# Modulated transformer block: latent attention, gated linear attention, convolutional gated MLP

A Trainium2 kernel in Tile, and a series of changes to it. Each change is traced through the code, then its result is given.

The kernel takes 512 latent tokens and 256 context tokens through one block: modulated normalisation, eight attention heads in the e1 pool, four gated linear attention heads in egl, a gated merge and output projection in emg, and a feed-forward part with a nine-tap convolution in eff. Most large matmuls split each fp32 operand into a high and a low F32R tile, and `mm3` sums three products in PSUM. The vectors of the second normalisation and the gate `gt1` are computed in pieces between other work: `mod_part` forms 256 partial columns on the Vector engine in an "mp" tile, and `mod_fin` or `mod_bcast` sums them over partitions with a matmul by ones into `modsh2`, `modsc2` or `gt1`. Most weights arrive by DMA from the sync queue into "raw" or "s4" tiles. The generated semaphores follow the recorded reads and writes of each tile, and each tag's fixed number of slots limits how far work runs ahead.

## The inputs

The reference program's inputs, by name, type and shape:

~~~text
x: float32 [1, 512, 1024]
c: float32 [1, 1024]
ctx: float32 [1, 256, 1024]
c_ctx: float32 [1024]
w_ada: float32 [1, 1024, 6144]
b_ada: float32 [1, 6144]
norm1_g: float32 [1, 1024]
w_in: float32 [1, 1024, 4800]
q_norm_g: float32 [1, 384]
w_uq: float32 [1, 384, 768]
kv_norm_g: float32 [1, 256]
w_ukv: float32 [1, 256, 1024]
gla_w_decay: float32 [1, 2, 16, 512]
gla_b_decay: float32 [1, 2, 512]
gla_norm_g: float32 [1, 128]
w_br_mla: float32 [1, 512, 1024]
w_br_gla: float32 [1, 512, 1024]
w_out: float32 [1, 1024, 1024]
norm2_g: float32 [1, 1024]
w_up: float32 [1, 1024, 5632]
conv_w: float32 [1, 3, 3, 2816]
conv_b: float32 [1, 2816]
w_down: float32 [1, 2816, 1024]
final_g: float32 [1024]
~~~

## The kernel

This version passes the check below. Parts that the changes do not touch are left out, as marked.

~~~python
from contextlib import ExitStack
import numpy as np
import concourse.bass as bass
import concourse.tile as tile
from concourse import mybir
from concourse._compat import with_exitstack
F32 = mybir.dt.float32
F32R = mybir.dt.float32r
I32 = mybir.dt.int32
AF = mybir.ActivationFunctionType
ALU = mybir.AluOpType
AX = mybir.AxisListType
T = 512
C = 256
D = 1024
KT = 8
NH = 8
GH = 4
FF = 2816
NF = FF // 128
EPS = 1e-6
ATT_SCALE = 96.0 ** -0.5
GQ_SCALE = 128.0 ** -0.5
CQ, CKV, CKR, CGQ, CGK, CGV, CGR, CLOW, CGA, CGB = (
    0, 384, 640, 672, 1184, 1696, 2208, 2720, 2752, 3776)
ROWS = [("c", 8), ("c_ctx", 8), ("norm1_g", 8), ("b_ada", 48), ("q_norm_g", 3), ("kv_norm_g", 2),
# ... lines 27 to 32 left out
NROWS = _r
# ... lines 34 to 58 left out
NCONST = 128 * 2 + 64 + 2
@with_exitstack
def block_kernel(ctx: ExitStack, tc: tile.TileContext, p, out):
    nc = tc.nc
    V, A, G, PE, SY = nc.vector, nc.scalar, nc.gpsimd, nc.tensor, nc.sync
    cnt = [0]
    def tl(pool, shape, dt, tag, bufs=None):
        cnt[0] += 1
        kw = {} if bufs is None else {"bufs": bufs}
        return pool.tile(shape, dt, name=f"{tag}_{cnt[0]}", tag=tag, **kw)
    cpool = ctx.enter_context(tc.tile_pool(name="cpool", bufs=1))
    small = ctx.enter_context(tc.tile_pool(name="small", bufs=2))
    s4 = ctx.enter_context(tc.tile_pool(name="s4", bufs=30))
    st = ctx.enter_context(tc.tile_pool(name="st", bufs=4))
    psp = ctx.enter_context(tc.tile_pool(name="psp", bufs=4, space=bass.MemoryType.PSUM))
    A.preload_act_table_set("natural_log_exp_and_others")
    def pb():
        return tl(psp, [128, 512], F32, "pb", 4)
    def p2():
        return tl(psp, [128, 1024], F32, "p2", 2)
    def S4(shape, dt=F32R):
        return tl(s4, shape, dt, "s4")
    def S4f():
        return S4([128, 1024], F32)
    def sm(n, tag, bufs=2):
        return tl(small, [128, n], F32, tag, bufs)
    def raw_tile():
        return tl(st, [128, 1024], F32, "raw", 3)
    def whl():
        return tl(st, [128, 1024], F32R, "whi", 4), tl(st, [128, 1024], F32R, "wlo", 4)
    def f(ap):
        return ap.bitcast(F32)
    def tt(eng, out_, a, b, op):
        return eng.tensor_tensor(out=out_, in0=a, in1=b, op=op)
    def sub(eng, out_, a, b):
        eng.tensor_tensor(out=out_, in0=a, in1=b, op=ALU.subtract)
    def split(hi, lo, src, eng=None):
        A.copy(hi, src)
        sub(eng or G, lo, src, f(hi))
    def mm3(o, sh, sl, mh, ml, first, last):
        PE.matmul(o, lhsT=sh, rhs=mh, start=first, stop=False)
        PE.matmul(o, lhsT=sh, rhs=ml, start=False, stop=False)
        PE.matmul(o, lhsT=sl, rhs=mh, start=False, stop=last)
    def mm(o, a, b, first=True, last=True):
        PE.matmul(o, lhsT=a, rhs=b, start=first, stop=last)
    def k3(t_, k, n):
        return t_[:, 0:k * n].rearrange("p (k n) -> p k n", k=k)
    def grp(ap, a):
        return ap.rearrange("p (a b) -> p a b", a=a)
    def rep(ap, a):
        return ap.rearrange("p (a b) -> p a b", a=1).broadcast_to([ap.shape[0], a, ap.shape[1]])
    def each(ap, n):
        return ap.rearrange("p (a b) -> p a b", b=1).broadcast_to([ap.shape[0], ap.shape[1], n])
    def rstd(ss, n, inv_n):
        v, r, t = sm(n, f"rv{n}"), sm(n, f"rr{n}"), sm(n, f"rt{n}")
        V.tensor_scalar(out=v, in0=ss, scalar1=inv_n, scalar2=EPS, op0=ALU.mult, op1=ALU.add)
        V.tensor_scalar(out=r.bitcast(I32), in0=v.bitcast(I32), scalar1=-0.5, scalar2=1597463007.0,
                        op0=ALU.mult, op1=ALU.add)
        V.tensor_scalar(out=v, in0=v, scalar1=-0.5, scalar2=None, op0=ALU.mult)
        for _ in range(3):
            if n == 1:
                V.tensor_scalar(out=t, in0=r, scalar1=r, scalar2=v, op0=ALU.mult, op1=ALU.mult)
                V.tensor_scalar(out=r, in0=t, scalar1=1.5, scalar2=r, op0=ALU.add, op1=ALU.mult)
            else:
                tt(V, t, r, r, ALU.mult)
                tt(V, t, t, v, ALU.mult)
                V.scalar_tensor_tensor(out=r, in0=t, scalar=1.5, in1=r, op0=ALU.add, op1=ALU.mult)
        return r
    def rstd_exp(ss, n, inv_n):
        v, r, t = sm(n, f"rv{n}"), sm(n, f"rr{n}"), sm(n, f"rt{n}")
        V.tensor_scalar(out=v, in0=ss, scalar1=-0.5 * inv_n, scalar2=-0.5 * EPS, op0=ALU.mult, op1=ALU.add)
        A.activation(r, v, AF.Ln, scale=-2.0)
        A.activation(r, r, AF.Exp, scale=-0.5)
        if n == 1:
            V.tensor_scalar(out=t, in0=r, scalar1=r, scalar2=v, op0=ALU.mult, op1=ALU.mult)
            V.tensor_scalar(out=r, in0=t, scalar1=1.5, scalar2=r, op0=ALU.add, op1=ALU.mult)
        else:
            tt(V, t, r, r, ALU.mult)
            tt(V, t, t, v, ALU.mult)
            V.scalar_tensor_tensor(out=r, in0=t, scalar=1.5, in1=r, op0=ALU.add, op1=ALU.mult)
        return r
    def view(name):
        return p[name][0].rearrange("(k p) n -> p k n", p=128)
    w_in, w_ada, w_uq, w_ukv = view("w_in"), view("w_ada"), view("w_uq"), view("w_ukv")
    w_brm, w_brg, w_out, w_up, w_down = (view("w_br_mla"), view("w_br_gla"), view("w_out"), view("w_up"),
                                         view("w_down"))
    def load_cols(w, c0, n=128, k0=0, k1=KT):
        r = raw_tile()
        SY.dma_start(out=k3(r, k1 - k0, n), in_=w[:, k0:k1, c0:c0 + n])
        return r
    def split_w(r, n=1024, eng=None):
        h, l = whl()
        split(h[:, 0:n], l[:, 0:n], r[:, 0:n], eng)
        return h, l
    cst = tl(cpool, [128, NCONST], F32, "cst")
    pcol = tl(cpool, [128, 128], F32, "pcol")
    cwT = tl(cpool, [128, 198], F32, "cwT")
    ident = cst[:, 0:128]
    twice_diag = cst[:, 128:256]
    below = cst[:, 256:320]
    sel = cst[:, 320:322]
    ones = tl(cpool, [128, 1], F32, "ones")
    V.memset(ones, 1.0)
    csilu = tl(cpool, [128, KT], F32, "csilu")
    modsh2 = tl(cpool, [128, 8], F32, "modsh2")
    modsc2 = tl(cpool, [128, 8], F32, "modsc2")
    b1sc = tl(cpool, [128, 8], F32, "b1sc")
    b2sc = tl(cpool, [128, 8], F32, "b2sc")
    def cols(name, j, n):
        return pcol[:, ROW0[name] + j:ROW0[name] + j + n]
    def col(name, j):
        return cols(name, j, 1)
    def mod_part(c0, acc, tile_):
        for k0 in (0, 4):
            r3 = k3(tile_(), 4, 256)
            SY.dma_start(out=r3, in_=w_ada[:, k0:k0 + 4, c0:c0 + 256])
            for k in range(4):
                c_ = csilu[:, k0 + k:k0 + k + 1]
                if k0 + k == 0:
                    V.tensor_scalar(out=acc, in0=r3[:, k, :], scalar1=c_, scalar2=None, op0=ALU.mult)
                else:
                    V.scalar_tensor_tensor(out=acc, in0=r3[:, k, :], scalar=c_, in1=acc, op0=ALU.mult, op1=ALU.add)
        return acc
    def mod_small(acc, dst, add_cols, mul_cols):
        ps = pb()
        for i in range(2):
            mm(ps[:, i:i + 1], acc[:, i * 128:(i + 1) * 128], ones[:, 0:1])
        tt(V, dst, ps[:, 0:2], add_cols, ALU.add)
        if mul_cols is not None:
            tt(V, dst, dst, mul_cols, ALU.mult)
    def mod_fin(j, acc):
        j2 = 2 * (j % 4)
        if j < 4:
            mod_small(acc, modsh2[:, j2:j2 + 2], cols("b_ada", 24 + j2, 2), None)
        else:
            mod_small(acc, modsc2[:, j2:j2 + 2], b2sc[:, j2:j2 + 2], cols("norm2_g", j2, 2))
    def mp_tile():
        return sm(256, "mp", 2)
    def mod_norm2(j, tile_):
        return mod_part(3072 + j * 256, mp_tile(), tile_)
    def mod_bcast(acc, dst):
        ps = pb()
        mm(ps[:, 0:256], ones.broadcast_to([128, 128]), acc)
        tt(V, dst, dst, ps[:, 0:256], ALU.add)
    hTh = [S4([128, 2, 512]) for _ in range(4)]
    hTl = [S4([128, 2, 512]) for _ in range(4)]
    cTh, cTl = [], []
    def lat(kt, a=0, n=512):
        return hTh[kt // 2][:, kt % 2, a:a + n], hTl[kt // 2][:, kt % 2, a:a + n]
    def cxt(kt, a=0, n=256):
        return cTh[kt // 4][:, kt % 4, a:a + n], cTl[kt // 4][:, kt % 4, a:a + n]
    def tok(kt, t):
        return lat(kt, t * 128, 128) if t < 4 else cxt(kt, (t - 4) * 128, 128)
    def proj(w, ps, tokens=lat, n=512):
        wh, wl = k3(w[0], 8, 128), k3(w[1], 8, 128)
        for k in range(KT):
            h_, l_ = tokens(k)
            mm3(ps[:, 0:n], wh[:, k, :], wl[:, k, :], h_, l_, k == 0, k == 7)
    LF = S4([128, 1024])
    lfs = LF[:, 0:768]
    WD = S4([128, 1024])
    wst, smask = WD[:, 0:512], f(WD)[:, 512:1024]
    oT = [None] * 4
    cstat = grp(S4f()[:, 0:256], KT)
    with tc.tile_pool(name="e1", bufs=1) as e1:
        def EK(n=768, dt=F32):
            return tl(e1, [128, n], dt, "kT", 4)
        def EP():
            return tl(e1, [128, 768], F32, "P", 4)
        qtab = tl(e1, [128, 512], F32, "qtab")
        X0 = tl(e1, [128, 512], F32, "X", 1)
        pk, pk2, pw = X0[:, 0:128], X0[:, 128:256], grp(X0[:, 256:512], 2)
        ktab = tl(e1, [128, 512], F32, "pl", 2)
        V.memset(cstat, 0.0)
        G.memset(f(WD), 0.0)
        def load_rows(eng, name, k):
            src = p[name]
            if name == "c_ctx":
                src = src.rearrange("(a b) -> a b", b=128)
            elif name == "gla_b_decay":
                src = src[0].rearrange("x (a b) -> (x a) b", b=128)
            else:
                src = src.rearrange("x (a b) -> (x a) b", b=128)
            r0 = ROW0[name]
            eng.dma_start(out=pk[r0:r0 + k, :] if r0 < NROW1 else pk2[r0 - NROW1:r0 - NROW1 + k, :], in_=src)
        last = [None]
        def in_turn(out_, in_):
            if last[0] is None:
                last[0] = SY.dma_start(out=out_, in_=in_)
            else:
                with tc.issue_after(last[0].ins):
                    last[0] = SY.dma_start(out=out_, in_=in_)
        def load_ada(j):
            a_, b_ = S4([128, 8, 128], F32), k3(raw_tile(), 8, 128)
            in_turn(a_, w_ada[:, :, j * 128:j * 128 + 128])
            in_turn(b_, w_ada[:, :, 1024 + j * 128:1024 + j * 128 + 128])
            return a_, b_
        kvw = [[S4([128, 4, 256]) for _ in range(2)] for _ in range(2)]
        def load_w(j):
            r = EK()
            in_turn(r[:, 0:640], w_in[:, j, CQ:CQ + 640])
            split(kvw[j // 4][0][:, j % 4, :], kvw[j // 4][1][:, j % 4, :], r[:, 384:640])
            return split_w(r, 384)
        def load_x(t):
            x_t = S4([128, 1024], F32)
            src = p["x"][0, t * 128:(t + 1) * 128, :] if t < 4 else p["ctx"][0, (t - 4) * 128:(t - 3) * 128, :]
            in_turn(x_t, src)
            return x_t
        for i_, (name, k) in enumerate(ROWS):
            load_rows((A if i_ < 4 else G), name, k)
        SY.dma_start(out=cst, in_=p["consts"][:, 0:NCONST])
        xs = [load_x(t) for t in range(2)]
        junk = tl(e1, [128, 1024], mybir.dt.bfloat16, "ph", 2)
        def normalise(t0, n):
            ss = sm(n, f"ssx{n}")
            for t in range(n):
                A.activation(junk, xs[t0 + t], AF.Square, accum_out=ss[:, t:t + 1])
            r_ = rstd_exp(ss, n, 1.0 / D)
            with tc.issue_after(stat.ins):
                for t in range(n):
                    V.tensor_scalar(out=xs[t0 + t], in0=xs[t0 + t], scalar1=r_[:, t:t + 1], scalar2=None, op0=ALU.mult)
        ps0 = pb()
        PE.transpose(ps0[:, 0:16], pk[0:16, :], ident[0:16, 0:16])
        cc = pcol[:, 0:16]
        V.tensor_copy(cc, ps0[:, 0:16])
        se, sc_ = sm(16, "se", 1), sm(16, "sc_", 1)
        A.activation(se, cc, AF.Exp, scale=-1.0)
        V.tensor_scalar(out=se, in0=se, scalar1=1.0, scalar2=None, op0=ALU.add)
        V.reciprocal(sc_, se)
        tt(V, csilu, cc[:, 0:8], sc_[:, 0:8], ALU.mult)
        V.tensor_copy(cstat[:, :, 0], csilu)
        stat = tt(V, cstat[:, :, 1], cc[:, 8:16], sc_[:, 8:16], ALU.mult)
        ps0 = pb()
        PE.transpose(ps0[:, 0:NROW1], pk[0:NROW1, :], ident[0:NROW1, 0:NROW1])
        V.tensor_copy(pcol[:, 16:NROW1], ps0[:, 16:NROW1])
        for dst, j in ((b1sc, 8), (b2sc, 32)):
            V.tensor_scalar(out=dst, in0=pcol[:, ROW0["b_ada"] + j:ROW0["b_ada"] + j + 8], scalar1=1.0, scalar2=None,
                            op0=ALU.add)
        shc, scc = tl(small, [128, 8, 2], F32, "shc", 1), tl(small, [128, 8, 2], F32, "scc", 1)
        def modulation(j, ada):
            mp = pb()
            for i in range(2):
                for rnd in range(2):
                    for g in range(4):
                        kt = 2 * g + rnd
                        mm(mp[32 * g:32 * g + 32, 128 * i:128 * i + 128], cstat[:, kt, :], ada[i][:, kt, :], rnd == 0,
                           rnd == 1)
            rows = EP()[:, 0:256]
            V.tensor_copy(rows, mp[:, 0:256])
            mm(mp[:, 256:258], rows[:, 0:128], sel)
            mm(mp[:, 258:260], rows[:, 128:256], sel)
            V.tensor_scalar(out=shc[:, j, :], in0=mp[:, 256:258], scalar1=col("b_ada", j), scalar2=None, op0=ALU.add)
            V.tensor_scalar(out=scc[:, j, :], in0=mp[:, 258:260], scalar1=b1sc[:, j:j + 1], scalar2=col("norm1_g", j),
                            op0=ALU.add, op1=ALU.mult)
        def modulated(j, ctx_, t0=0, n=None):
            n = n or (2 if ctx_ else 4)
            tp = pb()
            for t in range(n):
                PE.transpose(tp[:, t * 128:(t + 1) * 128], xs[4 * ctx_ + t0 + t][:, j * 128:(j + 1) * 128], ident)
            ht = EP()
            A.activation(ht[:, 0:128 * n], tp[:, 0:128 * n], AF.Identity, scale=scc[:, j, ctx_:ctx_ + 1],
                         bias=shc[:, j, ctx_:ctx_ + 1])
            h_, l_ = cxt(j) if ctx_ else lat(j, t0 * 128, n * 128)
            V.tensor_copy(h_, ht[:, 0:128 * n])
            sub(G if ctx_ else V, l_, ht[:, 0:128 * n], f(h_))
        def load_misc():
            r = raw_tile()
            r3 = k3(r, 8, 64)
            SY.dma_start(out=r3[:, :, 0:32], in_=w_in[:, :, CKR:CKR + 32])
            SY.dma_start(out=r3[:, :, 32:64], in_=w_in[:, :, CLOW:CLOW + 32])
            mh, ml_ = S4([128, 8, 128]), S4([128, 8, 128])
            src = k3(raw_tile(), 8, 128)
            V.tensor_copy(src[:, :, 0:32], r3[:, :, 0:32])
            sw_o = src[:, :, 32:64].rearrange("p k (a s d) -> p k a s d", a=2, s=2)
# ... lines 333 to 340 left out
        def decay_weights():
            r = raw_tile()
            for d in range(2):
                SY.dma_start(out=r[64 * d:64 * d + 16, 0:512], in_=p["gla_w_decay"][0, d])
            wd2 = S4([128, 2, 512])
            for d in range(2):
                rw = slice(64 * d, 64 * d + 16)
                split(wd2[rw, 0, :], wd2[rw, 1, :], r[rw, 0:512], V)
            for d in range(2):
                rw = slice(64 * d, 64 * d + 16)
                for n in range(3):
                    SY.dma_start(out=f(wst)[64 * d + 16 * n:64 * d + 16 * n + 16, :], in_=f(wd2)[rw, n % 2, :])
# ... lines 353 to 362 left out
        def kv_w(j, k):
            return [kvw[j // 4][i][:, j % 4, k * 128:(k + 1) * 128] for i in range(2)]
        def latents(j, a, b):
            h_, l_ = lat(j, a, b - a)
            f_, l8 = j == 0 and a == 0, j == 7
            for k in range(2):
                mm3(kb_[k][:, a:b], *kv_w(j, k), h_, l_, f_, l8)
            for k in range(3):
                ws = slice(k * 128, (k + 1) * 128)
                mm3(qb_[k][:, a:b], wj[j][0][:, ws], wj[j][1][:, ws], h_, l_, f_, l8)
# ... lines 373 to 376 left out
        for j in range(8):
# ... lines 378 to 410 left out
            if j >= 1:
                latents(j, 0, 512)
        def spread(ps, r_, n):
            for t in range(n):
                mm(ps[:, t * 128:(t + 1) * 128], r_[:, t:t + 1].broadcast_to([128, 128]), ident)
        def squares(banks, n):
            sq = [EK() for _ in banks]
            for i, (s_, b_) in enumerate(zip(sq, banks)):
                A.activation(s_[:, 0:128 * n], b_, AF.Square)
                if i:
                    tt(V, sq[0][:, 0:128 * n], sq[0][:, 0:128 * n], s_[:, 0:128 * n], ALU.add)
            return sq[0]
        def factors(sq, n, width):
            ss = pb()
            for t in range(n):
                mm(ss[:, t:t + 1], sq[:, t * 128:(t + 1) * 128], ones[:, 0:1])
            return rstd_exp(ss[:, 0:n], n, 1.0 / width)
        kvLh, kvLl, kvC = S4([128, 2, 512]), S4([128, 2, 512]), S4([128, 4, 256])
        def kvl(k, t=None):
            if t is None:
                return (kvLh[:, k, :], kvLl[:, k, :]), (kvC[:, k, :], kvC[:, 2 + k, :])
            if t < 4:
                return kvLh[:, k, t * 128:(t + 1) * 128], kvLl[:, k, t * 128:(t + 1) * 128]
            a = (t - 4) * 128
            return kvC[:, k, a:a + 128], kvC[:, 2 + k, a:a + 128]
        def kv_norm(banks, rk, n, i):
            rp = pb()
            spread(rp, rk, n)
            rb = EP()
            A.copy(rb[:, 0:128 * n], rp[:, 0:128 * n])
            for k in range(2):
                kn = EP()
                V.scalar_tensor_tensor(out=kn[:, 0:128 * n], in0=banks[k], scalar=col("kv_norm_g", k),
                                       in1=rb[:, 0:128 * n], op0=ALU.mult, op1=ALU.mult)
                split(*kvl(k)[i], kn[:, 0:128 * n], V)
        mps = [None, None]
        def misc(i):
            mps[i] = pb()
            tokens, n = ((lat, 512), (cxt, 256))[i]
            for k in range(KT):
                h_, l_ = tokens(k)
                mm3(mps[i][:, 0:n], mwh[:, k, :], mwl[:, k, :], h_, l_, k == 0, k == 7)
            for d in range(2):
                src = mps[i][64 + 32 * d:96 + 32 * d, 0:n]
                hi = lfs[64 * d:64 * d + 32, 512 * i:512 * i + n]
                A.copy(hi, src)
                sub(V, lfs[64 * d + 32:64 * d + 64, 512 * i:512 * i + n], src, f(hi))
        VV = [S4([128, 1024]) for _ in range(6)]
# ... lines 459 to 485 left out
        def prep_q(h):
            qp = pb()
            for k in range(3):
                mm3(qp, wqh[k][:, h, :], wql[k][:, h, :], qch[k], qcl[k], k == 0, k == 2)
            X = tl(e1, [128, 512], F32, "X", 1)
            tt(V, X, qp, qtab, ALU.mult)
            q2 = S4([128, 2, 512])
            V.tensor_copy(q2[:, 0, :], X)
            sub(V, q2[:, 1, :], X, f(q2[:, 0, :]))
            return q2
# ... lines 496 to 507 left out
        def values(t):
            ps = pb()
            for k in range(2):
                sh, sl = kvl(k, t)
                mm3(ps, sh, sl, wvh[:, k * 512:(k + 1) * 512], wvl[:, k * 512:(k + 1) * 512], k == 0, k == 1)
            v4 = VV[t].rearrange("p (r b d) -> p r b d", r=4, b=4)
            p4 = ps.rearrange("p (r i d) -> p r i d", r=4, i=2)
            A.copy(v4[:, :, 0::3, :], p4)
            sub(V, v4[:, :, 1:3, :], p4, f(v4[:, :, 0::3, :]))
# ... lines 517 to 558 left out
        def softmax(h, q2):
            i = h % 2
            P = []
            for n in range(4):
                cs = slice(n * 128, (n + 1) * 128)
                sp = p2()
                for (a, b) in ((0, 512), (512, 768)):
                    mm3(sp[:, a:b], q2[:, 0, cs], q2[:, 1, cs], kTh[i][:, a:b], kTl[i][:, a:b], True, True)
                mx, rs = sm(1, "mx", 4), sm(1, "rs", 4)
                V.tensor_reduce(out=mx, in_=sp[:, 0:768], op=ALU.max, axis=AX.X, negate=True)
                pt = EP()
                A.activation(pt, sp[:, 0:768], AF.Exp, bias=mx, accum_out=rs)
                V.reciprocal(rs, rs)
                G.tensor_scalar(out=pt, in0=pt, scalar1=rs, scalar2=1.0, op0=ALU.mult, op1=ALU.mult)
                P.append(pt)
            return P
        def heads_out(h, po):
            i, pr = h % 2, h // 2
            if i == 0:
                oT[pr] = S4([128, 2, 512])
            rw, ro = slice(64 * i, 64 * i + 64), slice(64 - 64 * i, 128 - 64 * i)
            hi, lo = oT[pr][rw, 0, :], oT[pr][rw, 1, :]
            A.copy(hi, po[rw, :])
            rest = tl(e1, [128, 512], F32, "pl", 2)
            A.copy(rest[rw, :], po[ro, :])
            sub(V, lo, po[rw, :], f(hi))
            tt(G, lo, f(lo), rest[rw, :], ALU.add)
        pend = [None]
        def attend(h, P):
            i, pr = h % 2, h // 2
            po = pb()
            vs = slice(h * 128, (h + 1) * 128)
            for half in range(2):
                for kk in range(3):
                    tp = pb()
                    for m in range(2):
                        for n in range(2):
                            PE.transpose(tp[:, m * 256 + n * 128:m * 256 + (n + 1) * 128],
                                         P[2 * half + n][:, (2 * kk + m) * 128:(2 * kk + m + 1) * 128], ident)
                    ph, pl = tl(e1, [128, 512], F32R, "ph", 2), tl(e1, [128, 512], F32R, "pl", 2)
                    c_ = A.copy(ph, tp)
                    if half == 0 and kk == 1 and pend[0] is not None:
                        with tc.issue_after(c_.ins):
                            heads_out(*pend[0])
                    sub(V, pl, tp, f(ph))
                    for m in range(2):
                        kt = 2 * kk + m
                        for x in (ph, pl):
                            mm(po[:, half * 256:(half + 1) * 256], VV[kt][:, vs], x[:, m * 256:(m + 1) * 256],
                               kt == 0 and x is ph, kt == 5 and x is pl)
                    if (h, half, kk) in between:
                        gla_v(0, between.index((h, half, kk)))
            pend[0] = (h, po)
        glav, wv = [], [None, None]
        between = [(5, 1, 2), (6, 0, 2), (6, 1, 2), (7, 0, 1), (7, 0, 2), (7, 1, 0)]
        def gla_v_weights(half):
            wv[half] = []
            for k0 in (0, 4):
                r = raw_tile()
                SY.dma_start(out=k3(r, 4, 256), in_=w_in[:, k0:k0 + 4, CGV + half * 256:CGV + half * 256 + 256])
                h_, l_ = split_w(r)
                for k in range(4):
                    wv[half].append((k3(h_, 4, 256)[:, k, :], k3(l_, 4, 256)[:, k, :]))
        def gla_v(half, t):
            if half == 0 and t % 2 == 0:
                glav.append(S4([128, 2, 512], F32))
            ps = pb()
            for k in range(KT):
                sh, sl = tok(k, t)
                mm3(ps[:, 0:256], sh, sl, *wv[half][k], k == 0, k == 7)
            A.copy(glav[t // 2][:, t % 2, half * 256:half * 256 + 256], ps[:, 0:256])
        for h in range(NH):
            P = softmax(h, q2s[h])
            if h == 0:
                for t in range(2, 6):
                    values(t)
                q2s.append(prep_q(1))
            if h + 1 < NH:
                prep_k(h + 1)
            if h + 2 < NH:
                q2s.append(prep_q(h + 2))
            if h == 5:
                gla_v_weights(0)
            attend(h, P)
            if h == 6:
                parts = [mod_norm2(0, S4f)]
            elif h == 7:
                parts.append(mod_norm2(1, S4f))
        heads_out(*pend[0])
        gla_v_weights(1)
        for t in range(6):
            gla_v(1, t)
            if t in (1, 3):
                mod_fin(t // 2, parts[t // 2])
                parts.append(mod_norm2(t // 2 + 2, S4f))
    def sigmoid(dst, ps):
        A.activation(dst, ps, AF.Exp, scale=-1.0)
        A.activation(dst, dst, AF.Ln, bias=1.0)
        A.activation(dst, dst, AF.Exp, scale=-1.0)
    yT = [None] * GH
    m1 = [None] * 4
    gt1 = S4([128, 1024], F32)
    G.dma_start(out=gt1, in_=p["b_ada"][0:1, 2048:3072].broadcast_to([128, 1024]))
    with tc.tile_pool(name="egl", bufs=1) as eg:
        G.memset(smask, 1.0)
        G.memset(grp(smask, 4)[:, :, 0:1], 0.0)
        one_c = ones[:, 0:1].broadcast_to([128, 256])
        def E2(tag, n, bufs):
            return tl(eg, [128, 2, n], F32, tag, bufs)
        def w2():
            return tl(eg, [128, 512], F32, "w2", 2)
        def proj_kq(h):
            wk = split_w(load_cols(w_in, CGK + h * 128))
            kp = p2()
            proj(wk, kp)
            proj(wk, kp[:, 512:768], cxt, 256)
            gk = tl(eg, [128, 768], F32, "gk", 1)
            A.copy(gk, kp[:, 0:768])
            wq = split_w(load_cols(w_in, CGQ + h * 128))
            qp = pb()
            proj(wq, qp)
            gq = tl(eg, [128, 512], F32, "gq", 1)
            A.activation(gq, qp, AF.Copy, scale=GQ_SCALE)
            return gk, gq
        def decay(h):
            zp, zc = p2(), [pb(), pb()]
            T1, T2, C1, C2 = E2("T1", 512, 2), E2("T2", 512, 2), E2("C1", 256, 1), E2("C2", 256, 1)
            for d in range(2):
                rw = slice(64 * d, 64 * d + 64)
                wd = wst[rw, h * 128:(h + 1) * 128]
                mm(zp[:, d * 512:(d + 1) * 512], wd, lfs[rw, 0:512])
                mm(zc[d][:, 0:256], wd, lfs[rw, 512:768])
            z2 = (zp[:, 0:512], zp[:, 512:1024])
            c2 = (zc[0][:, 0:256], zc[1][:, 0:256])
# ... lines 693 to 705 left out
            for d, (mi, la, tot) in enumerate(((63, 127, 255), (64, 0, 0))):
                B4 = grp(T1[:, d, :], 4)
                V.tensor_copy(ml[:, 0, 4 * d:4 * d + 4], B4[:, :, mi])
                V.tensor_copy(ml[:, 1, 4 * d:4 * d + 4], B4[:, :, la])
                sub(V, grp(T2[:, d, :], 4), B4, B4[:, :, mi:mi + 1].broadcast_to([128, 4, 128]))
                V.tensor_scalar(out=C2[:, d, :], in0=C1[:, d, :], scalar1=C1[:, d, tot:tot + 1], scalar2=-1.0,
                                op0=ALU.subtract, op1=ALU.mult)
# ... lines 713 to 718 left out
        def g8(t_):
            return t_.rearrange("p d (a b) -> p (d a) b", a=4)
        def apply(kq, dec):
            gk, gq = kq
            T1, T2, C1, C2, ml = dec
            Qp, Qi = S4([128, 2, 512], F32), S4([128, 2, 512], F32)
            tt(G, C1, rep(gk[:, 512:768], 2), C1, ALU.mult)
            tt(V, Qp, rep(gq, 2), T1, ALU.mult)
            tt(V, T2, rep(gk[:, 0:512], 2), T2, ALU.mult)
            tt(V, g8(T1), g8(T2), each(ml[:, 2, :], 128), ALU.mult)
            tt(V, g8(Qi), g8(Qp), each(ml[:, 0, :], 128), ALU.mult)
            return Qp, Qi
        ORDER = ([0, 1, 2, 3], [3, 2, 1, 0])
        def vh(h, t):
            return glav[t // 2][:, t % 2, h * 128:(h + 1) * 128]
        def to_tokens(dec):
            T1, T2, C1, C2, ml = dec
            tp, tc_ = p2(), pb()
            for d in range(2):
                for t in range(2):
                    PE.transpose(tc_[:, d * 256 + t * 128:d * 256 + (t + 1) * 128], C1[:, d, t * 128:(t + 1) * 128], ident)
            V.tensor_copy(C2, grp(tc_, 2))
            for d in range(2):
                for t in ORDER[d][:3]:
                    PE.transpose(tp[:, d * 512 + t * 128:d * 512 + (t + 1) * 128], T1[:, d, t * 128:(t + 1) * 128], ident)
            A.copy(T1[:, 0, 0:384], tp[:, 0:384])
            A.copy(T1[:, 1, 128:512], tp[:, 640:1024])
        def states(h, dec):
            T1, T2, C1, C2, ml = dec
            up = p2()
            St = tl(eg, [128, 2, 4, 128], F32, "S", 1)
            for d in range(2):
                for t in range(2):
                    mm(up[:, d * 512:d * 512 + 128], C2[:, d, t * 128:(t + 1) * 128], vh(h, 4 + t), t == 0, t == 1)
                for n in range(3):
                    t = ORDER[d][n]
                    mm(up[:, d * 512 + (n + 1) * 128:d * 512 + (n + 2) * 128], T1[:, d, t * 128:(t + 1) * 128], vh(h, t))
            for d in range(2):
                A.copy(St[:, d, ORDER[d][0], :], up[:, d * 512:d * 512 + 128])
            for n in range(3):
                for d in range(2):
                    t, t_ = ORDER[d][n], ORDER[d][n + 1]
                    V.scalar_tensor_tensor(out=St[:, d, t_, :], in0=St[:, d, t, :], scalar=ml[:, 1, 4 * d + t:4 * d + t + 1],
                                           in1=up[:, d * 512 + (n + 1) * 128:d * 512 + (n + 2) * 128],
                                           op0=ALU.mult, op1=ALU.add)
            return St
        def output(h, dec, Q, St):
            K = dec[1]
# ... lines 767 to 769 left out
            for t in range(4):
                c0, c1 = slice(t * 128, t * 128 + 64), slice(t * 128 + 64, t * 128 + 128)
                cs = slice(t * 128, t * 128 + 128)
                mm(xp[:, c0], K[:, 1, cs], Qp[:, 1, c0])
                mm(xp[0:64, c1], K[:, 0, c0], Qp[:, 0, c1])
                mm(xp[64:128, c1], K[:, 1, c1], Qp[:, 1, c1])
                ys = slice(t * 64, t * 64 + 64)
                mm(yp[0:64, ys], K[:, 0, c0], Qp[:, 0, c0])
                mm(yp[64:128, ys], K[:, 0, c1], Qp[:, 0, c1])
            Am = w2()
            tt(V, grp(Am, 4), grp(xp, 4), rep(twice_diag, 4), ALU.mult)
            for hf in range(2):
                rw = slice(64 * hf, 64 * hf + 64)
                V.copy_predicated(grp(Am, 4)[rw, :, rw], below.bitcast(I32).rearrange("p (a b) -> p a b", a=1)[rw]
                                  .broadcast_to([64, 4, 64]), grp(yp[rw, :], 4))
            op = pb()
            for t in range(4):
                cs = slice(t * 128, (t + 1) * 128)
                mm(op[:, cs], Qi[:, 0, cs], St[:, 0, t, :], True, False)
                mm(op[:, cs], Qi[:, 1, cs], St[:, 1, t, :], False, False)
                mm(op[:, cs], Am[:, cs], vh(h, t), False, True)
            on = w2()
            A.activation(on, op, AF.Square)
            so = sm(4, "so")
            V.tensor_reduce(out=so, in_=grp(on, 4), op=ALU.add, axis=AX.X)
            ro = rstd_exp(so, 4, 1.0 / 128)
            tt(V, grp(on, 4), grp(op, 4), each(ro, 128), ALU.mult)
            return on
        def gate(h):
            wr = split_w(load_cols(w_in, CGR + h * 128))
            rp = pb()
            proj(wr, rp)
            gr = tl(eg, [128, 512], F32, "gr", 1)
            sigmoid(gr, rp)
            tt(V, gr, rp, gr, ALU.mult)
            return gr
        def gate_out(h, on, gr):
            tp = pb()
            for t in range(4):
                cs = slice(t * 128, (t + 1) * 128)
                PE.transpose(tp[:, cs], on[:, cs], ident)
            V.scalar_tensor_tensor(out=gr, in0=tp, scalar=col("gla_norm_g", 0), in1=gr, op0=ALU.mult, op1=ALU.mult)
            yT[h] = S4([128, 2, 512])
            split(yT[h][:, 0, :], yT[h][:, 1, :], gr, V)
        def merge_mla(j):
            wga = split_w(load_cols(w_in, CGA + j * 128))
            ga = pb()
            proj(wga, ga)
            sg = tl(eg, [128, 512], F32, "sg", 1)
            sigmoid(sg, ga)
            wbm = split_w(load_cols(w_brm, j * 128, k1=4), 512)
            bm = pb()
            for k in range(4):
                mm3(bm, k3(wbm[0], 4, 128)[:, k, :], k3(wbm[1], 4, 128)[:, k, :], oT[k][:, 0, :], oT[k][:, 1, :], k == 0,
                    k == 3)
            if j % 2 == 0:
                m1[j // 2] = S4([128, 2, 512], F32)
            tt(V, m1[j // 2][:, j % 2, :], bm, sg, ALU.mult)
        dec = decay(0)
        kq = proj_kq(0)
        Q = apply(kq, dec)
        gr = gate(0)
        mod_fin(2, parts[2])
        mod_fin(3, parts[3])
        to_tokens(dec)
        for h in range(GH):
            St = states(h, dec)
            on = output(h, dec, Q, St)
            part = mod_part(2048 + h * 256, mp_tile(), S4f)
            if h + 1 < GH:
                dec = decay(h + 1)
                merge_mla(2 * h)
                kq = proj_kq(h + 1)
            else:
                merge_mla(2 * h)
                merge_mla(2 * h + 1)
            gate_out(h, on, gr)
            if h + 1 < GH:
                Q = apply(kq, dec)
                gr = gate(h + 1)
                to_tokens(dec)
                mod_bcast(part, gt1[:, h * 256:(h + 1) * 256])
                part = mod_norm2(4 + h, S4f)
                merge_mla(2 * h + 1)
                mod_fin(4 + h, part)
    emf = ctx.enter_context(tc.tile_pool(name="emf", bufs=1))
    x2 = [tl(emf, [128, 1024], F32, f"x2{t}") for t in range(4)]
    for t in range(4):
        SY.dma_start(out=x2[t], in_=p["x"][0, t * 128:(t + 1) * 128, :])
    mg = [None] * 8
    wo = []
    def load_wo(k):
        r = raw_tile()
        SY.dma_start(out=r, in_=w_out[:, k, :])
        h_, l_ = S4([128, 1024]), S4([128, 1024])
        split(h_, l_, r, V if k in (5, 7) else G)
        wo.append((h_, l_))
    def up_weights(i):
        return split_w(load_cols(w_up, FF + i * 128)), split_w(load_cols(w_up, i * 128))
    def up_mm(w, ps, a, b):
        for w_, p_ in zip(w, ps):
            wh, wl = k3(w_[0], 8, 128), k3(w_[1], 8, 128)
            for k in range(KT):
                mm3(p_[:, a:b], wh[:, k, :], wl[:, k, :], h2h[k // 2][:, k % 2, a:b], h2l[k // 2][:, k % 2, a:b],
                    k == 0, k == 7)
    with tc.tile_pool(name="emg", bufs=1) as em_:
        def merge_weights(j):
            return (split_w(load_cols(w_in, CGB + j * 128)), split_w(load_cols(w_brg, j * 128, k1=4), 512))
        ahead = merge_weights(0)
        for j in range(8):
            wgb, wbg = ahead
            gb = pb()
            proj(wgb, gb)
            if j + 1 < 8:
                ahead = merge_weights(j + 1)
            bg = pb()
            for k in range(4):
                mm3(bg, k3(wbg[0], 4, 128)[:, k, :], k3(wbg[1], 4, 128)[:, k, :], yT[k][:, 0, :], yT[k][:, 1, :], k == 0,
                    k == 3)
            sg = tl(em_, [128, 512], F32, "sg", 2)
            sigmoid(sg, gb)
            tt(V, sg, bg, sg, ALU.mult)
            tt(V, sg, sg, m1[j // 2][:, j % 2, :], ALU.add)
            mg[j] = S4([128, 2, 512])
            split(mg[j][:, 0, :], mg[j][:, 1, :], sg, V)
            if j in (1, 2, 3, 5):
                load_wo(len(wo))
            if j == 0:
                mod_bcast(part, gt1[:, 768:1024])
                part = mod_norm2(7, lambda: tl(em_, [128, 1024], F32, "xn", 2))
            elif j == 2:
                mod_fin(7, part)
        for k in range(4, 8):
            load_wo(k)
        h2h = [S4([128, 2, 512]) for _ in range(4)]
        h2l = [S4([128, 2, 512]) for _ in range(4)]
        def w_out_norm(t):
            cs = slice(t * 128, (t + 1) * 128)
            mp = p2()
            for k in range(8):
                for half in range(2):
                    hs = slice(half * 512, (half + 1) * 512)
                    mm3(mp[:, hs], mg[k][:, 0, cs], mg[k][:, 1, cs], wo[k][0][:, hs], wo[k][1][:, hs], k == 0, k == 7)
            xn = tl(em_, [128, 1024], F32, "xn", 2)
            for half in range(2):
                hs = slice(half * 512, (half + 1) * 512)
                tt(V, xn[:, hs], mp[:, hs], gt1[:, hs], ALU.mult)
                tt(V, x2[t][:, hs], x2[t][:, hs], xn[:, hs], ALU.add)
            s2 = sm(1, "s2")
            A.activation(xn, x2[t], AF.Square, accum_out=s2)
            r2 = rstd_exp(s2, 1, 1.0 / D)
            V.tensor_scalar(out=xn, in0=x2[t], scalar1=r2, scalar2=None, op0=ALU.mult)
            return xn
        def transposed(t, xn):
            cs = slice(t * 128, (t + 1) * 128)
            for kk in range(2):
                tp = pb()
                for k in range(4):
                    PE.transpose(tp[:, k * 128:(k + 1) * 128], xn[:, (4 * kk + k) * 128:(4 * kk + k + 1) * 128], ident)
                ht = tl(em_, [128, 4, 128], F32, "ht2", 2)
                for k in range(4):
                    kt = 4 * kk + k
                    V.tensor_scalar(out=ht[:, k, :], in0=tp[:, k * 128:(k + 1) * 128], scalar1=modsc2[:, kt:kt + 1],
                                    scalar2=modsh2[:, kt:kt + 1], op0=ALU.mult, op1=ALU.add)
                for k in range(2):
                    split(h2h[2 * kk + k][:, :, cs], h2l[2 * kk + k][:, :, cs], ht[:, 2 * k:2 * k + 2, :], V)
# ... lines 936 to 947 left out
        transposed(3, n1)
        w0.append([])
        for c0 in (FF + 256, 256):
            h_, l_ = S4([128, 1024]), S4([128, 1024])
            split(h_, l_, load_cols(w_up, c0))
            w0[2].append((h_, l_))
        z0 = p2()
        ps0.append((z0[:, 0:512], z0[:, 512:1024]))
        up_mm(w0[2], ps0[2], 0, 256)
        for i in range(3):
            up_mm(w0[i], ps0[i], 256, 512)
    with tc.tile_pool(name="eff", bufs=1) as ef:
        fg = tl(ef, [128, 1024], F32, "fg")
        gt2 = tl(ef, [128, 1024], F32, "gt2")
        G.dma_start(out=gt2, in_=p["b_ada"][0:1, 5120:6144].broadcast_to([128, 1024]))
        G.dma_start(out=fg, in_=p["final_g"].rearrange("(a b) -> a b", a=1).broadcast_to([128, 1024]))
        hid, gelu = [], []
        def up_out(i, ps):
            gp, vp = ps
            ac = tl(ef, [128, 512], F32, "ac", 2)
            def cw(dy, dx):
                n = ((dy + 1) * 3 + dx + 1) * NF + i
                return cwT[:, n:n + 1]
# ... lines 971 to 973 left out
            for dy in (-1, 0, 1):
                for dx in (-1, 0, 1):
# ... lines 976 to 979 left out
                    V.scalar_tensor_tensor(out=a3[:, r0:r1, c0:c1], in0=g3[:, r0 + dy:r1 + dy, c0 + dx:c1 + dx],
                                           scalar=cw(dy, dx), in1=a3[:, r0:r1, c0:c1], op0=ALU.mult, op1=ALU.add)
            gelu.append(A.activation(ac, ac, AF.Gelu))
            tt(V, ac, vp, ac, ALU.mult)
            hd = S4([128, 2, 512])
# ... lines 985 to 1004 left out
        def down(k, t, half, w, a=0, n=512):
            cs, hs = slice(t * 128, (t + 1) * 128), slice(half * 512 + a, half * 512 + a + n)
            mm3(acc[t][half][:, a:a + n], hid[k][:, 0, cs], hid[k][:, 1, cs], w[0][:, hs], w[1][:, hs], k == 0,
                k == NF - 1)
        def down_weights(k):
            r = raw_tile()
            SY.dma_start(out=r, in_=w_down[:, k, :])
            return split_w(r)
        NL = 4
# ... lines 1014 to 1016 left out
        for k in range(NF - NL):
# ... lines 1018 to 1023 left out
            for t in range(4):
                for half in range(2):
                    down(k, t, half, w)
        def residual(eng, t, o_t, a, b, ps):
            tt(V, o_t[:, a:b], ps, gt2[:, a:b], ALU.mult)
            tt(eng, x2[t][:, a:b], x2[t][:, a:b], o_t[:, a:b], ALU.add)
# ... lines 1030 to 1075 left out
TC_KW = {"schedule_with_timeline_sim": True}
_INS = ["x", "c", "ctx", "c_ctx", "w_ada", "b_ada", "norm1_g", "w_in", "q_norm_g", "w_uq", "kv_norm_g", "w_ukv",
        "gla_w_decay", "gla_b_decay", "gla_norm_g", "w_br_mla", "w_br_gla", "w_out", "norm2_g", "w_up", "conv_w",
        "conv_b", "w_down", "final_g"]
def kernel(**inputs):
# ... lines 1081 to 1084 left out
    for name in _INS + ["consts"]:
        a = _constants() if name == "consts" else np.ascontiguousarray(inputs[name])
        arrays[f"in_{name}_dram"] = a
        args[name] = nc.dram_tensor(f"in_{name}_dram", a.shape, mybir.dt.from_np(a.dtype), kind="ExternalInput").ap()
    out = nc.dram_tensor("out_0_dram", (1, T, D), F32, kind="ExternalOutput").ap()
# ... lines 1090 to 1094 left out
~~~

## The check

Each version is built for the chip and then run in the instruction-level simulator with its race detector on. The run must end, and the outputs must be finite and agree with the reference within bounds. A version can fail by a data race (a PSUM bank conflict among them), a semaphore race, a deadlock, NaN or inf, wrong values, a read of memory that it has not written, or a refusal by the build. The simulator fills memory that was never written with NaN and refuses most reads of bytes that still belong to an earlier tile. Tile gives a tile its slot at its first write; tiles of one tag take their slots in the order in which the code first writes them, while other ready work may be reordered; a deadlock over slots is found when the kernel is built.

## Change 1, to the kernel above

~~~diff
--- before.py
+++ after.py
@@ -848,10 +848,8 @@
                 Q = apply(kq, dec)
                 gr = gate(h + 1)
                 to_tokens(dec)
-                mod_bcast(part, gt1[:, h * 256:(h + 1) * 256])
-                part = mod_norm2(4 + h, S4f)
                 merge_mla(2 * h + 1)
-                mod_fin(4 + h, part)
+            mod_bcast(part, gt1[:, h * 256:(h + 1) * 256])
     emf = ctx.enter_context(tc.tile_pool(name="emf", bufs=1))
     x2 = [tl(emf, [128, 1024], F32, f"x2{t}") for t in range(4)]
     for t in range(4):
~~~

The change drops the loop's calls of mod_norm2 and mod_fin for indices 4 to 6 and runs mod_bcast at the end of every head's pass, the last included. Two things are to be checked: whether each 256-column slice of gt1 receives its part from mod_bcast exactly once, and whether every column of modsc2 is written before transposed reads it.

`part = mod_part(2048 + h * 256, mp_tile(), S4f)` runs in each of four passes, and `mod_bcast(part, gt1[:, h * 256:(h + 1) * 256])` now closes each of them. The slices for h = 0, 1 and 2 receive one addition. For h = 3 the slice is `gt1[:, 768:1024]`, and `part` still names that tile when the emg loop at j == 0 executes `mod_bcast(part, gt1[:, 768:1024])`. The last slice receives its part twice, a wrong value in written memory.

`mod_fin` with an index of 4 or more writes `modsc2[:, j2:j2 + 2]`, where j2 = 2 * (j % 4). Indices 4, 5 and 6, which cover columns 0 to 5, came from `mod_fin(4 + h, part)`, and the diff deletes that call. `mod_fin(7, part)` fills columns 6 and 7 only. `transposed` uses `scalar1=modsc2[:, kt:kt + 1]` starting at kt = 0, so its first scale comes from bytes with no writer. The doubled slice shows only when finished outputs are compared, so this read is met first.

Verdict: it reads memory that it has not written, or goes out of bounds.

Result: the version read memory that it had not written, or went out of bounds.

~~~text
RuntimeError: Attempt to read data for sbuf tensor modsc2_7_78 (id: 12) accessed memory that's uninitialized
~~~

## Change 2, to the kernel above

~~~diff
--- before.py
+++ after.py
@@ -157,9 +157,9 @@
     twice_diag = cst[:, 128:256]
     below = cst[:, 256:320]
     sel = cst[:, 320:322]
-    ones = tl(cpool, [128, 1], F32, "ones")
+    ones = tl(cpool, [128, 128], F32, "ones")
     V.memset(ones, 1.0)
-    csilu = tl(cpool, [128, KT], F32, "csilu")
+    cstat = tl(cpool, [128, KT, 32], F32, "cstat")
     modsh2 = tl(cpool, [128, 8], F32, "modsh2")
     modsc2 = tl(cpool, [128, 8], F32, "modsc2")
     b1sc = tl(cpool, [128, 8], F32, "b1sc")
@@ -173,7 +173,7 @@
             r3 = k3(tile_(), 4, 256)
             SY.dma_start(out=r3, in_=w_ada[:, k0:k0 + 4, c0:c0 + 256])
             for k in range(4):
-                c_ = csilu[:, k0 + k:k0 + k + 1]
+                c_ = cstat[:, k0 + k, 0:1]
                 if k0 + k == 0:
                     V.tensor_scalar(out=acc, in0=r3[:, k, :], scalar1=c_, scalar2=None, op0=ALU.mult)
                 else:
@@ -193,12 +193,12 @@
         else:
             mod_small(acc, modsc2[:, j2:j2 + 2], b2sc[:, j2:j2 + 2], cols("norm2_g", j2, 2))
     def mp_tile():
-        return sm(256, "mp", 2)
+        return sm(256, "mp", 1)
     def mod_norm2(j, tile_):
         return mod_part(3072 + j * 256, mp_tile(), tile_)
     def mod_bcast(acc, dst):
         ps = pb()
-        mm(ps[:, 0:256], ones.broadcast_to([128, 128]), acc)
+        mm(ps[:, 0:256], ones, acc)
         tt(V, dst, dst, ps[:, 0:256], ALU.add)
     hTh = [S4([128, 2, 512]) for _ in range(4)]
     hTl = [S4([128, 2, 512]) for _ in range(4)]
@@ -219,7 +219,6 @@
     WD = S4([128, 1024])
     wst, smask = WD[:, 0:512], f(WD)[:, 512:1024]
     oT = [None] * 4
-    cstat = grp(S4f()[:, 0:256], KT)
     with tc.tile_pool(name="e1", bufs=1) as e1:
         def EK(n=768, dt=F32):
             return tl(e1, [128, n], dt, "kT", 4)
@@ -285,8 +284,7 @@
         A.activation(se, cc, AF.Exp, scale=-1.0)
         V.tensor_scalar(out=se, in0=se, scalar1=1.0, scalar2=None, op0=ALU.add)
         V.reciprocal(sc_, se)
-        tt(V, csilu, cc[:, 0:8], sc_[:, 0:8], ALU.mult)
-        V.tensor_copy(cstat[:, :, 0], csilu)
+        tt(V, cstat[:, :, 0], cc[:, 0:8], sc_[:, 0:8], ALU.mult)
         stat = tt(V, cstat[:, :, 1], cc[:, 8:16], sc_[:, 8:16], ALU.mult)
         ps0 = pb()
         PE.transpose(ps0[:, 0:NROW1], pk[0:NROW1, :], ident[0:NROW1, 0:NROW1])
@@ -641,16 +639,18 @@
                 gla_v_weights(0)
             attend(h, P)
             if h == 6:
-                parts = [mod_norm2(0, S4f)]
+                part = mod_norm2(0, raw_tile)
             elif h == 7:
-                parts.append(mod_norm2(1, S4f))
+                mod_fin(0, part)
+                part = mod_norm2(1, raw_tile)
         heads_out(*pend[0])
         gla_v_weights(1)
         for t in range(6):
             gla_v(1, t)
             if t in (1, 3):
-                mod_fin(t // 2, parts[t // 2])
-                parts.append(mod_norm2(t // 2 + 2, S4f))
+                mod_fin((t + 1) // 2, part)
+                part = mod_norm2((t + 3) // 2, raw_tile)
+        mod_fin(3, part)
     def sigmoid(dst, ps):
         A.activation(dst, ps, AF.Exp, scale=-1.0)
         A.activation(dst, dst, AF.Ln, bias=1.0)
@@ -829,8 +829,6 @@
         kq = proj_kq(0)
         Q = apply(kq, dec)
         gr = gate(0)
-        mod_fin(2, parts[2])
-        mod_fin(3, parts[3])
         to_tokens(dec)
         for h in range(GH):
             St = states(h, dec)
@@ -848,10 +846,8 @@
                 Q = apply(kq, dec)
                 gr = gate(h + 1)
                 to_tokens(dec)
-                mod_bcast(part, gt1[:, h * 256:(h + 1) * 256])
-                part = mod_norm2(4 + h, S4f)
                 merge_mla(2 * h + 1)
-                mod_fin(4 + h, part)
+            mod_bcast(part, gt1[:, h * 256:(h + 1) * 256])
     emf = ctx.enter_context(tc.tile_pool(name="emf", bufs=1))
     x2 = [tl(emf, [128, 1024], F32, f"x2{t}") for t in range(4)]
     for t in range(4):
~~~

The change keeps cstat in cpool in place of csilu, widens ones, gives mp one buffer, moves early mod_norm2 loads to raw_tile, and reduces the head loop's modulation work to mod_part and mod_bcast. Two things are to be checked: whether all eight columns of modsc2 are written before transposed reads them, and whether gt1[:, 768:1024] has the last head's part added exactly once.

Columns of `modsc2` come in pairs from `mod_fin` with indices 4 to 7, through `j2 = 2 * (j % 4)`. The diff places indices 0, 1, 2 and 3 inside e1, and those fill the eight columns of `modsh2`. In the head loop it deletes `part = mod_norm2(4 + h, S4f)` and `mod_fin(4 + h, part)`, which served h = 0, 1, 2 and so columns 0 to 5. What stays is `mod_fin(7, part)` at j == 2 of the emg loop, for columns 6 and 7. `transposed` starts with kk = 0, k = 0, hence kt = 0, and passes `modsc2[:, kt:kt + 1]` as `scalar1`. Six of the eight columns that it needs have no writer, the first of them at once.

For `gt1[:, 768:1024]`, the pass h = 3 now ends with `mod_bcast`, and the emg loop at j == 0 calls `mod_bcast(part, gt1[:, 768:1024])` on the same `part`. The addition happens twice. That is a second fault, but it leaves written, finite data and shows only in the final comparison, after the read in `transposed`.

Verdict: it reads memory that it has not written, or goes out of bounds.

Result: the version read memory that it had not written, or went out of bounds.

~~~text
RuntimeError: Attempt to read data for sbuf tensor modsc2_7_78 (id: 12) accessed memory that's uninitialized
~~~

## Change 3, to the kernel above

~~~diff
--- before.py
+++ after.py
@@ -157,9 +157,9 @@
     twice_diag = cst[:, 128:256]
     below = cst[:, 256:320]
     sel = cst[:, 320:322]
-    ones = tl(cpool, [128, 1], F32, "ones")
+    ones = tl(cpool, [128, 128], F32, "ones")
     V.memset(ones, 1.0)
-    csilu = tl(cpool, [128, KT], F32, "csilu")
+    cstat = tl(cpool, [128, KT, 32], F32, "cstat")
     modsh2 = tl(cpool, [128, 8], F32, "modsh2")
     modsc2 = tl(cpool, [128, 8], F32, "modsc2")
     b1sc = tl(cpool, [128, 8], F32, "b1sc")
@@ -173,7 +173,7 @@
             r3 = k3(tile_(), 4, 256)
             SY.dma_start(out=r3, in_=w_ada[:, k0:k0 + 4, c0:c0 + 256])
             for k in range(4):
-                c_ = csilu[:, k0 + k:k0 + k + 1]
+                c_ = cstat[:, k0 + k, 0:1]
                 if k0 + k == 0:
                     V.tensor_scalar(out=acc, in0=r3[:, k, :], scalar1=c_, scalar2=None, op0=ALU.mult)
                 else:
@@ -193,12 +193,12 @@
         else:
             mod_small(acc, modsc2[:, j2:j2 + 2], b2sc[:, j2:j2 + 2], cols("norm2_g", j2, 2))
     def mp_tile():
-        return sm(256, "mp", 2)
+        return sm(256, "mp", 1)
     def mod_norm2(j, tile_):
         return mod_part(3072 + j * 256, mp_tile(), tile_)
     def mod_bcast(acc, dst):
         ps = pb()
-        mm(ps[:, 0:256], ones.broadcast_to([128, 128]), acc)
+        mm(ps[:, 0:256], ones, acc)
         tt(V, dst, dst, ps[:, 0:256], ALU.add)
     hTh = [S4([128, 2, 512]) for _ in range(4)]
     hTl = [S4([128, 2, 512]) for _ in range(4)]
@@ -219,7 +219,6 @@
     WD = S4([128, 1024])
     wst, smask = WD[:, 0:512], f(WD)[:, 512:1024]
     oT = [None] * 4
-    cstat = grp(S4f()[:, 0:256], KT)
     with tc.tile_pool(name="e1", bufs=1) as e1:
         def EK(n=768, dt=F32):
             return tl(e1, [128, n], dt, "kT", 4)
@@ -285,8 +284,7 @@
         A.activation(se, cc, AF.Exp, scale=-1.0)
         V.tensor_scalar(out=se, in0=se, scalar1=1.0, scalar2=None, op0=ALU.add)
         V.reciprocal(sc_, se)
-        tt(V, csilu, cc[:, 0:8], sc_[:, 0:8], ALU.mult)
-        V.tensor_copy(cstat[:, :, 0], csilu)
+        tt(V, cstat[:, :, 0], cc[:, 0:8], sc_[:, 0:8], ALU.mult)
         stat = tt(V, cstat[:, :, 1], cc[:, 8:16], sc_[:, 8:16], ALU.mult)
         ps0 = pb()
         PE.transpose(ps0[:, 0:NROW1], pk[0:NROW1, :], ident[0:NROW1, 0:NROW1])
@@ -641,16 +639,18 @@
                 gla_v_weights(0)
             attend(h, P)
             if h == 6:
-                parts = [mod_norm2(0, S4f)]
+                part = mod_norm2(0, raw_tile)
             elif h == 7:
-                parts.append(mod_norm2(1, S4f))
+                mod_fin(0, part)
+                part = mod_norm2(1, raw_tile)
         heads_out(*pend[0])
         gla_v_weights(1)
         for t in range(6):
             gla_v(1, t)
             if t in (1, 3):
-                mod_fin(t // 2, parts[t // 2])
-                parts.append(mod_norm2(t // 2 + 2, S4f))
+                mod_fin((t + 1) // 2, part)
+                part = mod_norm2((t + 3) // 2, raw_tile)
+        mod_fin(3, part)
     def sigmoid(dst, ps):
         A.activation(dst, ps, AF.Exp, scale=-1.0)
         A.activation(dst, dst, AF.Ln, bias=1.0)
@@ -829,8 +829,6 @@
         kq = proj_kq(0)
         Q = apply(kq, dec)
         gr = gate(0)
-        mod_fin(2, parts[2])
-        mod_fin(3, parts[3])
         to_tokens(dec)
         for h in range(GH):
             St = states(h, dec)
~~~

The change keeps cstat in cpool in place of csilu, widens ones, gives mp one buffer, and finishes mod_norm2 parts 0 to 3 inside the e1 pool through raw_tile. Two things are to be checked: whether each part in mp is consumed by mod_fin or mod_bcast before the next mod_part writes, and whether cstat[:, :, 0] holds the values of csilu for every mod_part.

The single "mp" slot is filled twelve times before the eff pool. In e1, `mod_norm2(0, raw_tile)` at h == 6 is followed at h == 7 by `mod_fin(0, part)` and then part 1. At t = 1, `(t + 1) // 2` is 1 and `(t + 3) // 2` is 2; at t = 3 they are 2 and 3; `mod_fin(3, part)` closes the pool. In egl, passes 0 to 2 run `mod_part`, `mod_bcast`, `mod_norm2(4 + h, S4f)`, `mod_fin(4 + h, part)`. Pass 3's part goes to `mod_bcast` at j == 0 of emg, just before `mod_norm2(7, ...)`, which `mod_fin(7, part)` reads at j == 2. Each consumer's matmul is traced before the next tile's first write, so the slot is released without a circle. Each raw tile of `mod_part` is likewise read by its own call before the next raw tile is written.

`csilu` held `cc[:, 0:8]` times `sc_[:, 0:8]`. That product now goes straight into `cstat[:, :, 0]`, after `V.memset(cstat, 0.0)`; the later `stat` line writes column 1 only. `cstat` has its own tag in cpool, which stays open to the end, so `cstat[:, k0 + k, 0:1]` supplies the same eight columns to every call of `mod_part`.

Verdict: it passes the check.

Result: the version passed the check.

## Change 4, to the kernel above

~~~diff
--- before.py
+++ after.py
@@ -872,16 +872,19 @@
             for k in range(KT):
                 mm3(p_[:, a:b], wh[:, k, :], wl[:, k, :], h2h[k // 2][:, k % 2, a:b], h2l[k // 2][:, k % 2, a:b],
                     k == 0, k == 7)
+    def mod_fin(j, part):
+        if j < 4:
+            mod_small(part, modsh2[:, 2 * j:2 * j + 2], cols("b_ada", 24 + 2 * j, 2), None)
+        else:
+            j2 = 2 * j - 8
+            mod_small(part, modsc2[:, j2:j2 + 2], b2sc[:, j2:j2 + 2], cols("norm2_g", j2, 2))
+    part = None
     with tc.tile_pool(name="emg", bufs=1) as em_:
-        def merge_weights(j):
-            return (split_w(load_cols(w_in, CGB + j * 128)), split_w(load_cols(w_brg, j * 128, k1=4), 512))
-        ahead = merge_weights(0)
         for j in range(8):
-            wgb, wbg = ahead
+            wgb = split_w(load_cols(w_in, CGB + j * 128))
             gb = pb()
             proj(wgb, gb)
-            if j + 1 < 8:
-                ahead = merge_weights(j + 1)
+            wbg = split_w(load_cols(w_brg, j * 128, k1=4), 512)
             bg = pb()
             for k in range(4):
                 mm3(bg, k3(wbg[0], 4, 128)[:, k, :], k3(wbg[1], 4, 128)[:, k, :], yT[k][:, 0, :], yT[k][:, 1, :], k == 0,
@@ -892,13 +895,12 @@
             tt(V, sg, sg, m1[j // 2][:, j % 2, :], ALU.add)
             mg[j] = S4([128, 2, 512])
             split(mg[j][:, 0, :], mg[j][:, 1, :], sg, V)
-            if j in (1, 2, 3, 5):
+            if j in (2, 4, 5, 6):
                 load_wo(len(wo))
-            if j == 0:
-                mod_bcast(part, gt1[:, 768:1024])
-                part = mod_norm2(7, lambda: tl(em_, [128, 1024], F32, "xn", 2))
-            elif j == 2:
-                mod_fin(7, part)
+            if part is not None:
+                mod_fin(j - 1, part)
+            part = mod_part(3072 + j * 256, tl(em_, [128, 256], F32, "mp", 2),
+                            lambda: tl(em_, [128, 1024], F32, "xn", 2))
         for k in range(4, 8):
             load_wo(k)
         h2h = [S4([128, 2, 512]) for _ in range(4)]
~~~

The change redefines mod_fin, resets part to None, computes norm2 modulation parts inside the emg loop, drops the merge_weights prefetch, and shifts the load_wo calls. Two things are to be checked: whether gt1[:, 768:1024] receives the last head's part before w_out_norm reads it, and whether mod_fin runs for index 7 so that modsc2[:, 6:8] is written before transposed.

After the head loop `part` holds `mod_part(2048 + h * 256, mp_tile(), S4f)` for h = 3. `part = None` drops that name, and the diff removes `mod_bcast(part, gt1[:, 768:1024])`. The loop in egl broadcasts only for h = 0, 1, 2. So `w_out_norm` multiplies by a `gt1[:, 768:1024]` that carries just the `b_ada` row from its DMA. These bytes are written, so this fault yields wrong values and shows only in the comparison of outputs.

The new emg loop calls `mod_fin(j - 1, part)` and then computes part j. At j = 0 the guard skips the call; j = 1 to 7 give indices 0 to 6. Part 7 is formed at j = 7, where the loop ends without finishing it, and `mod_fin(7, part)` is deleted. Indices 4, 5 and 6 write columns 0 to 5 of `modsc2`; columns 6 and 7 belong to index 7 alone. `transposed` at kk = 1, k = 2 has kt = 6 and reads `modsc2[:, kt:kt + 1]` from bytes with no writer. This is met before any output can be compared.

Verdict: it reads memory that it has not written, or goes out of bounds.

Result: the version read memory that it had not written, or went out of bounds.

~~~text
RuntimeError: Attempt to read data for sbuf tensor modsc2_7_78 (id: 12) accessed memory that's uninitialized
~~~
